# A change to a kernel

A Trainium2 kernel in Tile. Each change is traced through the code before it is run; then its result is given, and at the end why.

## The inputs

From the reference program:

~~~python
D_MODEL = 1024
BATCH = 1
SEQ = 512
DEPTH = 1
ATT_HEADS = 8
ATT_HEAD_DIM = 64
IDX_HEADS = 8
IDX_DIM = 64
TOPK_MAX = 256
Q_BLOCK = 128
ML_HEADS = 4
ML_HEAD_DIM = 128
ML_CHUNK = 64
CONV_WIDTH = 4
D_FF = 4 * D_MODEL
PLE_DIM = 256
ROPE_THETA = 10000.0
LN_EPS = 1e-5
DEEPNORM_ALPHA = (2.0 * DEPTH) ** 0.25
DEEPNORM_BETA = (8.0 * DEPTH) ** -0.25
IDX_W_SCALE = (IDX_HEADS ** -0.5) * (IDX_DIM ** -0.5)
ATT_W = ATT_HEADS * ATT_HEAD_DIM
IDX_QW = IDX_HEADS * IDX_DIM
ML_W = ML_HEADS * ML_HEAD_DIM
SPLIT_SPEC = (
    ('att_q', ATT_W), ('att_k', ATT_HEAD_DIM), ('att_v', ATT_HEAD_DIM),
    ('idx_q', IDX_QW), ('idx_k', IDX_DIM), ('idx_w', IDX_HEADS),
    ('ml_q', ML_W), ('ml_k', ML_W), ('ml_v', ML_W),
    ('ml_i', ML_HEADS), ('ml_f', ML_HEADS), ('ml_o', ML_W),
    ('gate_a', D_MODEL), ('gate_b', D_MODEL),
)
SPLIT_NAMES = tuple(n for n, _ in SPLIT_SPEC)
SPLIT_OFFSETS = tuple(int(o) for o in np.cumsum([w for _, w in SPLIT_SPEC])[:-1])
def setup_inputs(seed: int = 0) -> dict:
    key = jax.random.key(seed)
    ks = jax.random.split(key, 24)
    f32 = jnp.float32
    nrm = lambda k, shape, scale: jax.random.normal(k, shape, f32) * scale
    offsets = jax.random.randint(ks[2], (BATCH,), 0, 4096, dtype=jnp.int32)
    positions = offsets[:, None] + jnp.arange(SEQ, dtype=jnp.int32)[None, :]
    b_f = jnp.broadcast_to(jnp.linspace(3.0, 6.0, ML_HEADS, dtype=f32), (DEPTH, ML_HEADS))
    return {
        'x': nrm(ks[0], (BATCH, SEQ, D_MODEL), 1.0),
        'p': nrm(ks[1], (DEPTH, BATCH, SEQ, PLE_DIM), 1.0),
        'positions': positions,
        'w_in': nrm(ks[3], (DEPTH, D_MODEL, W_IN_COLS), D_MODEL ** -0.5),
        'conv_w': nrm(ks[4], (DEPTH, CONV_WIDTH, 2 * ML_W), CONV_WIDTH ** -0.5),
        'conv_b': nrm(ks[5], (DEPTH, 2 * ML_W), 0.01),
        'b_igate': nrm(ks[6], (DEPTH, ML_HEADS), 0.1),
        'b_fgate': b_f + nrm(ks[7], (DEPTH, ML_HEADS), 0.1),
        'ml_norm_g': 1.0 + nrm(ks[8], (DEPTH, ML_W), 0.02),
        'w_up_a': nrm(ks[9], (DEPTH, ATT_W, D_MODEL), ATT_W ** -0.5),
        'w_up_b': nrm(ks[10], (DEPTH, ML_W, D_MODEL), ML_W ** -0.5),
        'w_out': nrm(ks[11], (DEPTH, D_MODEL, D_MODEL), D_MODEL ** -0.5 * DEEPNORM_BETA),
        'ln1_g': 1.0 + nrm(ks[12], (DEPTH, D_MODEL), 0.02),
        'ln1_b': nrm(ks[13], (DEPTH, D_MODEL), 0.02),
        'w_ff1': nrm(ks[14], (DEPTH, D_MODEL, D_FF), D_MODEL ** -0.5),
        'w_ff2': nrm(ks[15], (DEPTH, D_FF, D_MODEL), D_FF ** -0.5 * DEEPNORM_BETA),
        'w_ple_gate': nrm(ks[16], (DEPTH, D_MODEL, D_MODEL), D_MODEL ** -0.5),
        'w_ple_proj': nrm(ks[17], (DEPTH, PLE_DIM, D_MODEL), PLE_DIM ** -0.5 * DEEPNORM_BETA),
        'ln2_g': 1.0 + nrm(ks[18], (DEPTH, D_MODEL), 0.02),
        'ln2_b': nrm(ks[19], (DEPTH, D_MODEL), 0.02),
    }
def setup_inputs(seed=0):
    import zlib
    import numpy as np
    out = dict(_drawn_inputs(seed))
    spreads = {}
    factors = {'conv_b': 8.0,
     'b_igate': 64.0,
     'ml_norm_g': 74.622,
     'ln1_g': 2.835,
     'ln2_g': 24.499,
     'ln2_b': 24.0,
     'ln1_b': 6.823,
     'w_up_a': 3.895}
    for name, (base, spread) in spreads.items():
        noise = np.random.default_rng([zlib.crc32(name.encode()), seed]).standard_normal(out[name].shape)
        drawn = base * np.exp(spread * noise) if base else spread * noise
        out[name] = __import__('jax').numpy.asarray(drawn.astype(out[name].dtype))
    for name, factor in factors.items():
        out[name] = (out[name] * factor).astype(out[name].dtype)
    return out
~~~

## The kernel

This version passes the check below. Parts that the changes do not touch are left out, as marked.

~~~python
from contextlib import ExitStack
import concourse.bass as bass
import concourse.tile as tile
from concourse import mybir
from concourse._compat import with_exitstack
F32 = mybir.dt.float32
F32R = mybir.dt.float32r
I32 = mybir.dt.int32
AF = mybir.ActivationFunctionType
OP = mybir.AluOpType
PSUM = bass.MemoryType.PSUM
P = 128
S = 512
D = 1024
NT = S // P
KD = D // P
HEADS = 8
HD = 64
ML_H = 4
ML_D = 128
DFF = 4096
PLE = 256
TOPK = 128
ALPHA = 2.0 ** 0.25
EPS = 1e-5
IDX_W = (8 ** -0.5) * (64 ** -0.5)
NEG_CAUSAL = -3.0e38
NEG_TAKEN = -3.3e38
MASKED = -1.0e30
C_AQ, C_AK, C_AV, C_IQ, C_IK, C_IW = 0, 512, 576, 640, 1152, 1216
C_MQ, C_MK, C_MV, C_MI, C_MF, C_MO, C_GA, C_GB = 1224, 1736, 2248, 2760, 2764, 2768, 3280, 4304
KV = ((C_AK, 128), (C_IK, 72), (C_MI, 2 * ML_H))
PI_LO = 3.1415925
TWO_PI = 6.283185307179586
C1 = 6.28125
C2 = 0.0019350051879882812
C3 = TWO_PI - C1 - C2
MAGIC = 12582912.0
INV_FREQ = (
# ... lines 40 to 43 left out
def f(ap):
    return ap.bitcast(F32)
@with_exitstack
def block_kernel(ctx: ExitStack, tc: tile.TileContext, t, out):
    nc = tc.nc
    te, ve, se, ge, sy = nc.tensor, nc.vector, nc.scalar, nc.gpsimd, nc.sync
# ... lines 50 to 52 left out
    def pool(name, bufs=1, **kw):
        return tc.alloc_tile_pool(name=name, bufs=bufs, **kw)
    def open_pool(name, side=None, space=None, reuse="tile"):
        kw = {}
        if side:
            kw["side"] = side
        if space:
            kw["space"] = space
        cm = tc.tile_pool(name=name, bufs=1, reuse_waits=reuse, **kw)
        p = cm.__enter__()
        return p, (lambda: cm.__exit__(None, None, None))
    ps_pool, close_ps = open_pool("ps", space=PSUM)
    def acc(name):
        return ps_pool.tile([P, 512], F32, tag="acc", bufs=3, name=name)
    def aux(name):
        return ps_pool.tile([P, 512], F32, tag="aux", bufs=1, name=name)
    def misc(name):
        return ps_pool.tile([P, 512], F32, tag="misc", bufs=4, name=name)
    const, close_const = open_pool("const", side="left")
    gpool, close_g = open_pool("g", side="left")
    ypool, close_y = open_pool("y", side="left")
    xpool, close_x = open_pool("xT", side="left")
    wpool, close_w = open_pool("w1", side="left")
    rawpool, close_raw = open_pool("raw", side="right")
    big, close_big = open_pool("big", side="right")
    att, close_att = open_pool("att", side="right")
    gplaces = []
    def gtile(name, dtype=F32R, n=None):
        if n is None:
            n = len(gplaces) % 4
            gplaces.append(n)
        return gpool.tile([P, 4, S], dtype, tag=f"g{n}", bufs=1, name=name)
    def split(src, hi, lo, lo_eng=None, copy=None):
        (copy or se.copy)(hi, src)
        low(lo_eng or ve, lo, src, hi)
    def low(eng, lo, src, hi):
        if eng is not ge:
            return eng.tensor_sub(lo, src, f(hi))
        w = src.shape[-1]
        for j in range(src.shape[1]):
            for c in range(0, w, 256):
                o = slice(c, min(c + 256, w))
                eng.tensor_sub(lo[:, j][..., o], src[:, j][..., o], f(hi[:, j][..., o]))
    def raw_tile(shape, name):
        return rawpool.tile(shape, F32, tag="wr", bufs=3, name=name)
    def load_w(src, a, b, name, lo_eng=None, off=0):
        raw = raw_tile([P, a, b], name + "r")
        if isinstance(src, list):
            c = 0
            for s_ in src:
                sy.dma_start(raw[:, :, c:c + s_.shape[-1]], s_)
                c += s_.shape[-1]
        else:
            sy.dma_start(raw, src)
        hi, lo = (wpool.tile([P, 1088], F32R, tag="w" + x, bufs=3, name=name + x)[:, off:off + a * b]
                  .rearrange("p (a b) -> p a b", a=a) for x in "hl")
        se.copy(hi, raw)
        n = max(1, a // 4)
        for k in range(0, a, n):
            (lo_eng or ge).tensor_sub(lo[:, k:k + n], raw[:, k:k + n], f(hi[:, k:k + n]))
        return hi, lo
    def chunked(src):
        return src.rearrange("(k p) c -> p k c", p=P)
    def mm3(ps, sh, sl, mh, ml, first, last, **kw):
        te.matmul(ps, sh, mh, start=first, stop=False, **kw)
        te.matmul(ps, sh, ml, start=False, stop=False, **kw)
        return te.matmul(ps, sl, mh, start=False, stop=last, **kw)
    def transpose4(dst, src, k0):
        for k in range(4):
            t_ = te.transpose(dst[:, k * P:(k + 1) * P], src[:, (k0 + k) * P:(k0 + k + 1) * P], ident)
        return t_
    warm = att.tile([P, 2 * P], F32R, tag="t1", bufs=1, name="warm")
    ve.memset(f(warm), 0.0)
    idle = aux("idle")
    for _ in range(20):
        te.matmul(idle[:, 0:2 * P], warm[:, 0:P], warm, start=True, stop=True)
    ident = const.tile([P, P], F32, name="ident")
    ge.memset(ident, 1.0)
    ge.affine_select(out=ident, in_=ident, compare_op=OP.is_equal, fill=0.0, base=0,
                     pattern=[[-1, P]], channel_multiplier=1)
    bias0 = const.tile([P, P], F32, name="bias0")
    ge.memset(bias0, 0.0)
    ge.affine_select(out=bias0, in_=bias0, compare_op=OP.is_ge, fill=MASKED, base=0,
                     pattern=[[-1, P]], channel_multiplier=1)
    mhalf = const.tile([P, 16], F32, name="mhalf")
    ve.memset(mhalf, -0.5)
    yaHL = ypool.tile([P, 8, S], F32R, tag="y", name="yaHL")
    yaH, yaL = yaHL[:, 0:4], yaHL[:, 4:8]
    xH = xpool.tile([P, KD, S], F32R, name="xH")
    xL = xpool.tile([P, KD, S], F32R, name="xL")
    def columns(kk, cols, name, lo_eng=None):
        rows = w_in[kk * 256:(kk + 1) * 256]
        return load_w([chunked(rows[:, c0:c0 + n]) for c0, n in cols], 2, sum(c[1] for c in cols), name + "w", lo_eng)
    passed = []
    def form_a(cols, name, lo_eng=None, first=0, bank=acc):
        width = sum(c[1] for c in cols)
        banks = {i: (aux if i == 0 else bank)(name + str(i)) for i in range(first, NT)}
        for kk in range(4):
            wh, wl = columns(kk, cols, name, lo_eng)
            for i in banks:
                for k in range(2):
                    kg = kk * 2 + k
                    mm = mm3(banks[i][:, :width], xH[:, kg, i * P:(i + 1) * P], xL[:, kg, i * P:(i + 1) * P],
                        wh[:, k, :], wl[:, k, :], kg == 0, kg == KD - 1)
            passed.append(mm)
        return banks
    xrs = big.tile([P, KD, S], F32, tag="big", bufs=1, name="xrs")
    kvw = {}
    def take(k):
        if k % 2 == 0:
            if k % 4 == 0:
                kvr.append(att.tile([P, 4, 208], F32, tag="pr", bufs=3, name="kvr"))
            raw = kvr[-1][:, k % 4:k % 4 + 2]
            (sy if k else se).dma_start(raw, t["w_kv"][:, k:k + 2])
            kvw[k // 2] = (raw, *(wpool.tile([P, 1088], F32R, tag="w" + x, bufs=3, name="kvw" + x)[:, :416]
                                  .rearrange("p (a b) -> p a b", a=2) for x in "hl"))
        sy.dma_start(xrs[:, k], t["xt"][:, k])
        if k == 0:
            se.activation(att.tile([P, P], F32, tag="t2", bufs=2, name="none"), f(warm[:, 0:P]), AF.Sin)
        split(xrs[:, k], xH[:, k], xL[:, k])
        if k % 2 == 0:
            split(*kvw[k // 2], ge, ve.tensor_copy if k == 0 else None)
    kvr = []
    pfs = const.tile([P, NT + 32], F32, name="pfs")
    ge.dma_start(pfs, t["pos_freq"])
    pos_i, invf = pfs[:, 0:NT].bitcast(I32), pfs[:, NT:]
    for k in range(KD):
        take(k)
    b1 = [(misc if i else aux)("kv") for i in range(NT)]
    for k in range(KD):
        wh, wl = (w[:, k % 2] for w in kvw[k // 2][1:])
        for kind in range(3):
            for i in range(NT):
                te.matmul(b1[i][:, :208], (xH, xL, xH)[kind][:, k, i * P:(i + 1) * P], (wh, wh, wl)[kind],
                          start=k == 0 and kind == 0, stop=k == KD - 1 and kind == 2)
    def swapped(ap, n):
        a = ap.ap
        return bass.AP(tensor=ap.tensor, offset=ap.offset + 32, ap=[list(a[0]), [64, n], [-32, 2], [1, 32]])
    def rope(ps, i, n, dst, eng):
        t1 = att.tile([P, n, 2, 32], F32, tag="t1", bufs=1, name="t1")
        t2 = att.tile([P, n, 2, 32], F32, tag="t2", bufs=2, name="t2")
        c = cosd[:, i].rearrange("p a b -> p (a b)")
        ve.tensor_mul(t1.rearrange("p n a b -> p n (a b)"), ps.rearrange("p (n d) -> p n d", n=n),
                      c[:, None, :].to_broadcast([P, n, 64]))
        ve.tensor_mul(t2, swapped(ps, n), sind[:, i][:, None].to_broadcast([P, n, 2, 32]))
        d0, d1 = dst[:, :, 0, :], dst[:, :, 1, :]
        m = 4 if eng is ge else n
        for k in range(0, n, m):
            eng.tensor_add(d0[:, k:k + m], t1[:, k:k + m].rearrange("p n a b -> p n (a b)"),
                           t2[:, k:k + m].rearrange("p n a b -> p n (a b)"))
        se.copy(d1, d0)
    def stacks(src, n, name, tag, bufs):
        st = att.tile([P, n, P], F32R, tag=tag, bufs=bufs, name=name)
        for g in range(n // 4):
            ps = misc(name + "p")
            transpose4(ps, src.rearrange("p n a b -> p (n a b)"), g * 4)
            v = ps.rearrange("p (h q) -> p h q", h=4)
            o = st[:, g * 4:g * 4 + 4, :]
            se.copy(o, v)
            ve.tensor_sub(o[64:128], v[64:128], f(o[64:128]))
        return st
    kiH = att.tile([P, S], F32R, name="kiH")
    kiL = att.tile([P, S], F32R, name="kiL")
    kaH = att.tile([P, S], F32R, name="kaH")
    kaL = att.tile([P, S], F32R, name="kaL")
    vHL = att.tile([P, NT, P], F32R, name="vHL")
    vH0 = att.tile([P, NT, P], F32R, name="vH0")
    ge.memset(f(vH0), 0.0)
    wi = const.tile([P, NT, HEADS], F32, name="wi")
    ifp = xpool.tile([P, NT, P], F32, tag="grow", name="ifp")
    ge.memset(ifp, 0.0)
    for i in range(NT):
        se.copy(ifp[:, i, 0:64].rearrange("p (a b) -> p a b", a=2)[:, :, 0:ML_H],
                b1[i][:, 200:208].rearrange("p (a b) -> p a b", a=2))
    cosd = const.tile([P, NT, 2, 32], F32, name="cosd")
    sind = const.tile([P, NT, 2, 32], F32, name="sind")
    pos_f = const.tile([P, NT], F32, name="pos_f")
    ve.tensor_copy(pos_f, pos_i)
    ang = att.tile([P, NT, 32], F32, tag="t1", bufs=1, name="ang")
    ve.tensor_mul(ang, pos_f[:, :, None].to_broadcast([P, NT, 32]), invf[:, None, :].to_broadcast([P, NT, 32]))
    kq = att.tile([P, 2, NT * 32], F32, tag="t2", bufs=2, name="kq")
    rr = att.tile([P, 2, NT * 32], F32, tag="rl", bufs=2, name="rr")
    ang = ang.rearrange("p i c -> p (i c)")
    for which in range(2):
        ve.tensor_scalar(kq[:, which], ang, 1.0 / TWO_PI, 0.25 * which, op0=OP.mult, op1=OP.add)
    ve.tensor_scalar(kq, kq, MAGIC, MAGIC, op0=OP.add, op1=OP.subtract)
    ve.scalar_tensor_tensor(rr, kq, -C1, ang[:, None, :].to_broadcast([P, 2, NT * 32]), op0=OP.mult, op1=OP.add)
    ve.scalar_tensor_tensor(rr, kq, -C2, rr, op0=OP.mult, op1=OP.add)
    ve.scalar_tensor_tensor(rr, kq, -C3, rr, op0=OP.mult, op1=OP.add)
    ve.tensor_scalar(rr[:, 1], rr[:, 1], TWO_PI / 4, None, op0=OP.add)
    ve.tensor_scalar(kq, rr, TWO_PI / 2, -TWO_PI, op0=OP.is_gt, op1=OP.mult)
    ve.tensor_add(rr, rr, kq)
    ve.tensor_scalar(kq, rr, -TWO_PI / 2, TWO_PI, op0=OP.is_lt, op1=OP.mult)
    ve.tensor_add(rr, rr, kq)
    ve.tensor_scalar(rr, rr, -PI_LO, PI_LO, op0=OP.max, op1=OP.min)
    sin_, cos_ = (rr[:, which].rearrange("p (i c) -> p i c", i=NT) for which in range(2))
    se.activation(sind[:, :, 1, :], sin_, AF.Sin)
    ve.tensor_scalar(sind[:, :, 0, :], sind[:, :, 1, :], -1.0, None, op0=OP.mult)
    se.activation(cosd[:, :, 0, :], cos_, AF.Sin)
    ve.tensor_copy(cosd[:, :, 1, :], cosd[:, :, 0, :])
    cwb = const.tile([P, 5, 8], F32, name="cwb")
    sy.dma_start(cwb, t["conv"])
    cw, cb = cwb[:, 0:4], cwb[:, 4]
    b3 = form_a([(C_IQ, 512)], "iq", first=1)
    for i in range(NT):
        ve.tensor_scalar(wi[:, i, :], b1[i][:, 192:200], IDX_W, None, op0=OP.mult)
        ps = misc("kp")
        for n, o in enumerate((128, 0)):
            k2 = att.tile([P, 1, 2, 64], F32, tag="k2", bufs=8, name="k2")
            rope(b1[i][:, o:o + 64], i, 1, k2, ve)
            with tc.issue_after(passed[2].ins):
                te.transpose(ps[:, n * P:(n + 1) * P], k2.rearrange("p n a b -> p (n a b)"), ident)
        split(ps[:, 0:P], kiH[:, i * P:(i + 1) * P], kiL[:, i * P:(i + 1) * P])
# ... lines 266 to 268 left out
    aqq = big.tile([P, 2, NT, S], F32, tag="big", bufs=1, name="aqq")
# ... lines 270 to 273 left out
    for i in range(1, NT):
# ... lines 275 to 278 left out
        sc = att.tile([P, n], F32, name=f"sc{i}")
        for h in range(HEADS):
# ... lines 281 to 283 left out
            rl = att.tile([P, S], F32, tag="rl", bufs=2, name="rl")[:, :n]
            se.activation(rl, ps[:, :n], AF.Relu)
            if h == 0:
                ve.tensor_scalar(sc, rl, wi[:, i, h:h + 1], None, op0=OP.mult)
            else:
                ve.scalar_tensor_tensor(sc, rl, wi[:, i, h:h + 1], sc, op0=OP.mult, op1=OP.add)
        ge.affine_select(out=sc[:, i * P:], in_=sc[:, i * P:], compare_op=OP.is_ge, fill=NEG_CAUSAL, base=0,
                         pattern=[[-1, P]], channel_multiplier=1)
        scores[i] = sc
    def choose(i):
        sc = scores[i]
        for r in range(TOPK // 8):
            m8 = att.tile([P, 16], F32, tag="m8", bufs=4, name="m8")[:, 0:8]
            ve.max(m8, sc)
            ve.match_replace(out=sc, in_to_replace=m8, in_values=sc, imm_value=NEG_TAKEN)
        ve.tensor_scalar(sc, sc, NEG_TAKEN, MASKED, op0=OP.not_equal, op1=OP.mult)
        biases[i] = sc
    bi = const.tile([ML_H, 1], F32, name="bi")
    bf = const.tile([ML_H, 1], F32, name="bf")
    am = xpool.tile([ML_H, S], F32, name="am")
    amHL = xpool.tile([36, S], F32R, name="amHL")
    cols = xpool.tile([P, NT, 16], F32, name="cols")
    sel = xpool.tile([36, ML_H, P], F32R, name="sel")
    def row_gates():
# ... lines 308 to 312 left out
        zf = att.tile([ML_H, S], F32, tag="rl", bufs=2, name="zf")
        l1 = att.tile([ML_H, S], F32, tag="rl", bufs=2, name="l1")
        bb = att.tile([ML_H, S], F32, tag="t1", bufs=1, name="bb")
        ve.tensor_scalar(zf, pif[32:32 + ML_H], bf, None, op0=OP.add)
        ve.scalar_tensor_tensor(l1, zf, -1.0, zf, op0=OP.mult, op1=OP.max)
        se.activation(l1, l1, AF.Exp, scale=-1.0)
        se.activation(l1, l1, AF.Ln, bias=1.0)
        ve.scalar_tensor_tensor(zf, zf, 0.0, l1, op0=OP.min, op1=OP.subtract)
        ve.memset(l1, 0.0)
        ve.tensor_tensor_scan(bb, zf, l1, 0.0, op0=OP.add, op1=OP.add)
        ve.scalar_tensor_tensor(zf, pif[:ML_H], bi, bb, op0=OP.add, op1=OP.subtract)
        ve.tensor_tensor_scan(am, zf, l1, 0.0, op0=OP.max, op1=OP.max)
        ve.tensor_add(bb, bb, am)
        se.activation(bb, bb, AF.Exp, scale=-1.0)
        ve.tensor_scalar(am, am, -1.0, None, op0=OP.mult)
        ge.memset(f(amHL), 0.0)
        se.copy(amHL[0:ML_H], am)
        ve.tensor_sub(amHL[32:36], am, f(amHL[0:ML_H]))
        pc = misc("pc")
        for i in range(NT):
            te.transpose(pc[:, i * 8:i * 8 + 4], zf[:, i * P:(i + 1) * P], ident[:ML_H, :ML_H])
            te.transpose(pc[:, i * 8 + 4:i * 8 + 8], bb[:, i * P:(i + 1) * P], ident[:ML_H, :ML_H])
        ve.tensor_copy(cols[:, :, 0:8], pc[:, :32].rearrange("p (i c) -> p i c", c=8))
        ge.memset(f(sel), 0.0)
        for base in (0, -32):
            ge.affine_select(out=sel, in_=f(sel), compare_op=OP.not_equal, fill=1.0, base=base,
                             pattern=[[-1, ML_H], [0, P]], channel_multiplier=1)
    gates, pairs = {}, {}
    def gate(d, which):
        c0 = (C_GA, C_GB)[which] + d * P
        wh, wl = load_w(chunked(w_in[:, c0:c0 + P]), KD, P, "wg")
        pg = acc("pg")
        for k in range(KD):
            mm3(pg, wh[:, k, :], wl[:, k, :], xH[:, k, :], xL[:, k, :], k == 0, k == KD - 1)
        if d % 2 == 0 and which == 0:
            pairs[d // 2] = gtile("th", F32)
        th = pairs[d // 2][:, d % 2 * 2 + which]
        se.activation(th, pg, AF.Tanh, scale=0.5)
        gates[d, which] = th
    dense = [(d, which) for d in range(KD) for which in range(2)]
    def scores_of(i, g):
        n = (i + 1) * P
        prs = []
        st8 = att.tile([P, 3, 4], F32, tag="st8", bufs=4, name="st8")
        for par in range(2):
            pr = att.tile([P, 2, S], F32, tag="pr", bufs=3, name="pr")
            for hh in range(2):
# ... lines 360 to 364 left out
                sm = att.tile([P, S], F32, tag="sm", bufs=2, name="sm")[:, :n]
                ve.tensor_tensor_reduce(out=sm, in0=ps[:, :n], in1=biases[i], op0=OP.add, op1=OP.min,
                                        scale=-0.125, scalar=3.0e38, accum_out=st8[:, 0, c:c + 1])
                se.activation(pr[:, hh, :n], sm, AF.Exp, bias=st8[:, 0, c:c + 1], scale=-1.0,
                              accum_out=st8[:, 1, c:c + 1])
            ve.reciprocal(st8[:, 2, par * 2:par * 2 + 2], st8[:, 1, par * 2:par * 2 + 2])
# ... lines 371 to 375 left out
    def values_of(i, g, prs):
        yps = aux("yps")
        for j in range(i + 1):
# ... lines 379 to 381 left out
            pH = att.tile([P, 4 * P], F32R, tag="ptH", bufs=2, name="ptH")
            pL = att.tile([P, 4 * P], F32R, tag="ptL", bufs=2, name="ptL")
# ... lines 384 to 386 left out
        up_ = att.tile([64, 4 * P], F32, tag="sm", bufs=2, name="yup")
        ys = att.tile([P, 2, P], F32, tag="ysum", bufs=1, name="ysum")
# ... lines 389 to 403 left out
    def queries(i, eng=ge):
        q2 = q2s[i % 2]
        rope(aq[:, i, :], i, HEADS, q2, eng)
        qs.append(stacks(q2, HEADS, "qa", "qs", 2))
    def cell_inputs(half):
        if half == 0:
            va = big.tile([P, NT, ML_H, 2, 130], F32R, tag="big", bufs=1, name="va")
# ... lines 411 to 416 left out
        for kk in range(2):
            wh, wl = load_w(chunked(w_in[kk * 512:(kk + 1) * 512, c0:c0 + 256]), 4, 256, "mvw", off=16)
            for i in range(NT):
                for k in range(4):
# ... lines 421 to 431 left out
    def fill(n):
        for _ in range(n):
            if todo:
                gate(*todo.pop(0))
            elif values:
                next(values.pop(0))
# ... lines 438 to 456 left out
    og = ml.tile([P, NT, 512], F32, name="og")
    grow = xpool.tile([P, 512], F32, tag="grow", name="grow")
    gd = t["ml_norm_g"]
    sy.dma_start(grow, bass.AP(tensor=gd.tensor, offset=gd.offset, ap=[[0, P], [1, 512]]))
    def output_gate():
        b6 = form_a([(C_MO, 512)], "mo")
        for i in range(NT):
            se.activation(og[:, i, :], b6[i], AF.Tanh, scale=0.5)
        for i in range(NT):
            ve.scalar_tensor_tensor(og[:, i, :], og[:, i, :], 1.0, grow, op0=OP.add, op1=OP.mult)
    def conv_silu(c, name):
        wh, wl = load_w(chunked(w_in[:, C_MQ + c * P:C_MQ + (c + 1) * P]), KD, P, name)
        ps = acc(name + "c")
        for k in range(KD):
            mm3(ps, wh[:, k, :], wl[:, k, :], xH[:, k, :], xL[:, k, :], k == 0, k == KD - 1)
        a = ml.tile([P, S], F32, tag="cva", bufs=2, name="cva")
        se.activation(a, ps, AF.Identity, bias=cb[:, c:c + 1], scale=cw[:, 3, c:c + 1])
        for sh in range(1, 4):
            ve.scalar_tensor_tensor(a[:, sh:], ps[:, :S - sh], cw[:, 3 - sh, c:c + 1], a[:, sh:],
                                    op0=OP.mult, op1=OP.add)
        th = ml.tile([P, S], F32, tag="cvt", bufs=2, name="cvt")
        se.activation(th, a, AF.Tanh, scale=0.5)
        ve.scalar_tensor_tensor(a, th, 1.0, a, op0=OP.add, op1=OP.mult)
        hi = ml.tile([P, S], F32R, tag=name + "h", bufs=2, name=name + "h")
        lo = ml.tile([P, S], F32R, tag=name + "l", bufs=2, name=name + "l")
        split(a, hi, lo)
        return hi, lo
    def cell_weights(h, qk):
        (qh, ql), (kh, kl) = qk
        nab = aux("nab")
        te.matmul(nab, sel[:, h, :], amHL, start=True, stop=True)
        ws = []
        for j in range(NT):
# ... lines 490 to 492 left out
            e = ml.tile([P, S], F32, tag="e", bufs=4, name="e")[:, :n]
            se.activation(e, nab[:, j * P:], AF.Exp, bias=cols[:, j, h:h + 1])
            ge.affine_select(out=e[:, :P], in_=e[:, :P], compare_op=OP.is_ge, fill=0.0, base=0,
                             pattern=[[1, P]], channel_multiplier=-1)
            ve.scalar_tensor_tensor(e, ps[:, :n], 0.25 * ML_D ** -0.5, e, op0=OP.mult, op1=OP.mult)
            wh = ml.tile([P, n], F32R, tag=f"wH{j}", bufs=1, name="wH")
            wl = ml.tile([P, n], F32R, tag=f"wL{j}", bufs=1, name="wL")
# ... lines 500 to 504 left out
    def cell_values(h, ws):
        sm = ml.tile([P, NT, 8], F32, tag="smm", bufs=2, name="smm")
        mvv = ml.tile([P, NT, 2], F32, tag="mvv", bufs=2, name="mvv")
        hn = ml.tile([P, NT, 130], F32, tag="hn", bufs=4, name="hn")
        for i in range(NT):
# ... lines 510 to 516 left out
            st6 = ml.tile([P, 6], F32, tag="st6", bufs=3, name="st6")
            ve.bn_stats(st6, hn[:, i, 0:P])
            ve.bn_aggr(mvv[:, i, :], st6)
        ve.scalar_tensor_tensor(sm[:, :, 1], hn[:, :, P], -1.0, hn[:, :, P], op0=OP.mult, op1=OP.max)
        ve.tensor_max(sm[:, :, 1], sm[:, :, 1], cols[:, :, 4 + h])
        ve.reciprocal(sm[:, :, 2], sm[:, :, 1])
        ve.tensor_mul(sm[:, :, 3], mvv[:, :, 1], sm[:, :, 2])
        ve.tensor_mul(sm[:, :, 3], sm[:, :, 3], sm[:, :, 2])
        ve.tensor_scalar(sm[:, :, 3], sm[:, :, 3], EPS, None, op0=OP.add)
        ge.tensor_tensor(out=sm[:, :, 4], in0=sm[:, :, 3], in1=mhalf[:, 0:NT], op=OP.pow)
        ve.tensor_mul(sm[:, :, 5], sm[:, :, 4], sm[:, :, 2])
        for i in range(NT):
            ve.tensor_scalar(hn[:, i, 0:P], hn[:, i, 0:P], mvv[:, i, 0:1], sm[:, i, 5:6], op0=OP.subtract, op1=OP.mult)
        hns[h] = hn
    def cell_out(h):
        hn = hns[h]
        ve.tensor_mul(hn[:, :, 0:P], hn[:, :, 0:P], og[:, :, h * P:(h + 1) * P])
        ps = misc("ybp")
        for i in range(NT):
            te.transpose(ps[:, i * P:(i + 1) * P], hn[:, i, 0:P], ident)
        ys = ml.tile([P, S], F32, tag="cvt", bufs=2, name="ybs")
        se.activation(ys, ps, AF.Copy, scale=0.5)
        split(ys, ybH[:, h], ybL[:, h])
    def up(d, which, yH, yL):
        uh, ul = load_w(chunked(t[("w_up_a", "w_up_b")[which]][0][:, d * P:(d + 1) * P]), 4, P, "wu")
        pu = acc("pu")
        for k in range(4):
            mm3(pu, uh[:, k, :], ul[:, k, :], yH[:, k, :], yL[:, k, :], k == 0, k == 3)
        m = gates[d, which]
        ve.scalar_tensor_tensor(m, m, 1.0, pu, op0=OP.add, op1=OP.mult)
    qk = [(conv_silu(0, "mq"), conv_silu(4, "mk"))]
    for h in range(ML_H):
# ... lines 549 to 565 left out
    def place(name, shape, dtype, n=None, pl=None):
        if n is None:
            n = len(places) % 4
            places.append(n)
        return (pl or w2).tile(shape, dtype, tag=f"w8{n}", bufs=1, name=name)
    half_loads = []
    def load_half(src, k, hh, name, lo_eng=None, pl=None, n=None):
        raw = raw_tile([P, 2, 512], name + "r")
        half_loads.append(sy.dma_start(raw, chunked(src[k * 256:(k + 1) * 256, hh * 512:(hh + 1) * 512])))
        w = place(name, [P, 2, 2, 512], F32R, n, pl)
        split(raw, w[:, 0], w[:, 1], lo_eng)
        return w[:, 0], w[:, 1]
    mpool, close_m = open_pool("m", side="right")
    ms = []
    w_out = t["w_out"][0]
    wo = [[]]
    for d in range(0, KD, 2):
        sums = []
        for e in (d, d + 1):
            up(e, 1, ybH, ybL)
            m = mpool.tile([P, S], F32, tag="m", bufs=4, name="m")
# ... lines 587 to 589 left out
        for e, m in enumerate(sums):
            mh, ml_ = both[:, 2 * e], both[:, 2 * e + 1]
            se.activation(mh, m, AF.Copy, scale=0.5)
            ve.scalar_tensor_tensor(ml_, m, 0.5, f(mh), op0=OP.mult, op1=OP.subtract)
            ms.append((mh, ml_))
        for k in ((), (0,), (1,), (2, 3))[d // 2]:
# ... lines 596 to 601 left out
    r = hpool.tile([P, NT, D], F32, name="r")
# ... lines 603 to 605 left out
    for n in (A11, A12, S4, S1, S2, S1, S3, A22, S3):
        for kind in ((hcH, hcL) if n not in (S1, S3) else (hcL,) if n in hcH else (hcH,)):
            kind[n] = hcp.tile([P, 4, 256], F32R, name=f"hc{n}{'HL'[kind is hcL]}")
# ... lines 609 to 612 left out
    def row(name, pl):
        a = t[name]
        tl = pl.tile([P, D], F32, name=name + "row")
        se.dma_start(tl, bass.AP(tensor=a.tensor, offset=a.offset, ap=[[0, P], [1, D]]))
        return tl
    g1, be1 = row("ln1_g", ln), row("ln1_b", ln)
    norm, normed = [], []
    def layer_norm(pl, src, dst, g, b, done=None, pieces=2, cut=D):
        st = pl.tile([P, pieces, 6], F32, tag="lst", bufs=2, name="lst")
# ... lines 622 to 624 left out
        ag = pl.tile([P, 6], F32, tag="lag", bufs=2, name="lag")
# ... lines 626 to 628 left out
        if cut < D:
            ve.tensor_scalar(ag[:, 4:5], ag[:, 0:1], -1.0, None, op0=OP.mult)
            ge.tensor_mul(ag[:, 5:6], ag[:, 4:5], ag[:, 3:4])
            c = slice(cut, D)
            se.activation(src[:, c], src[:, c], AF.Identity, bias=ag[:, 5:6], scale=ag[:, 3:4])
            ge.tensor_mul(src[:, c], src[:, c], g[:, c])
            ge.tensor_add(dst[:, c], src[:, c], b[:, c])
        for c in (slice(0, min(cut, 512)), slice(512, cut)):
            if c.stop > c.start:
                ve.scalar_tensor_tensor(src[:, c], src[:, c], ag[:, 0:1], g[:, c], op0=OP.subtract, op1=OP.mult)
                normed[:] = [ve.scalar_tensor_tensor(dst[:, c], src[:, c], ag[:, 3:4], b[:, c], op0=OP.mult, op1=OP.add)]
                if done:
                    done(c)
# ... lines 642 to 644 left out
    def half_product(ps, sh, sl, ws):
        for k, (wh, wl) in enumerate(ws):
            mm = mm3(ps, sh(k), sl(k), wh, wl, k == 0, k == len(ws) - 1)
        return mm
    def blocks(ws):
        return [(wh[:, k, :], wl[:, k, :]) for wh, wl in ws for k in range(2)]
    hb = [hbp.tile([P, 4, 256], F32, name=f"hb{kk}") for kk in range(2)]
    turned = []
    def h_factors(i):
        o = slice(i % 2 * P, i % 2 * P + P)
        def put(n, ps):
            split(ps.rearrange("p (k q) -> p k q", k=4), hcH[n][:, :, o], hcL[n][:, :, o])
        ps = [misc("hps0"), misc("hps1")]
# ... lines 658 to 664 left out
        a22 = ln.tile([P, 512], F32, tag="a22", bufs=1, name="a22")
# ... lines 666 to 678 left out
    pwd = dpool.tile([P, NT, D], F32, name="pwd")
    def ple_inputs():
        prw = ln.tile([P, 2, S], F32, name="prw")
        sy.dma_start(prw, t["pt"])
        pT = place("pT", [P, 2, 2, S], F32R, 0)
        pTH, pTL = pT[:, 0], pT[:, 1]
        split(prw, pTH, pTL)
        wp = [load_half(t["w_ple_proj"][0], 0, hh, "wp", (ge, ve)[hh], None, 3 - hh) for hh in range(2)]
        return pTH, pTL, wp
    w_ff1, w_ff2 = t["w_ff1"][0], t["w_ff2"][0]
    loads = []
    def queued(engine, op, *args, **kw):
        if engine in order_of:
            with tc.issue_after(order_of[engine].ins):
                order_of[engine] = getattr(engine, op)(*args, **kw)
        else:
            order_of[engine] = getattr(engine, op)(*args, **kw)
    order_of = {}
    with tc.issue_after(half_loads[-1].ins):
        for i in range(NT):
            sy.dma_start(r[:, i, :], x_d[i * P:(i + 1) * P, :])
    wo.append([load_half(w_out, k, 1, "wo", ve, wb) for k in range(4)])
    def out_projection(i, hh):
        c, tok = slice(hh * 512, (hh + 1) * 512), slice(i * P, (i + 1) * P)
        ps = acc("po")
        half_product(ps, lambda d: ms[d][0][:, tok], lambda d: ms[d][1][:, tok], blocks(wo[hh]))
        ve.scalar_tensor_tensor(r[:, i, c], r[:, i, c], ALPHA, ps, op0=OP.mult, op1=OP.add)
    def first_norm(i):
        layer_norm(ln, r[:, i, :], r[:, i, :], g1, be1)
# ... lines 708 to 720 left out
    def w1_rows(t, w):
        c = groups[t] * 1024 + w[1] * 512
        return w_ff1[w[0] * 512:(w[0] + 1) * 512, c:c + 512].rearrange("(k p) c -> p k c", p=P)
    def w1_load(t, w, issue=None):
# ... lines 725 to 727 left out
        if w == B21:
            tl = pools[e].tile([P, 4, 512], F32, tag=f"x{e}", bufs=1, name="w1q")
# ... lines 730 to 734 left out
        elif loads:
            with tc.issue_after(loads[-1].ins):
                loads.append(sy.dma_start(tl, w1_rows(t, w)))
        else:
# ... lines 739 to 741 left out
    def w1_factor(t, n):
        tl = w1q[t, W1_OF[n]]
        hi, lo = (pools[1].tile([P, 4, 512], F32R, tag="w1" + x, bufs=2, name="w1" + x) for x in "hl")
        for k in (slice(0, 2), slice(2, 4)):
            queued(se, "copy", hi[:, k], tl[:, k])
            queued(ve, "tensor_sub", lo[:, k], tl[:, k], f(hi[:, k]))
            if n in W1_ADD:
                ge.dma_start(out=tl[:, k], in_=w1_rows(t, W1_ADD[n])[:, k], accum_op=OP.add)
        if n == P6:
            for k in (slice(0, 2), slice(2, 4)):
                queued(ve, "tensor_add", w1q[t, B21][:, k], w1q[t, B21][:, k], tl[:, k])
        return hi, lo
    w1_load(0, B11)
    out_projection(NT - 1, 1)
# ... lines 756 to 761 left out
    def ple_projection(i, hh):
        ps = acc("ppw")
        tok = slice(i * P, (i + 1) * P)
        projected[:] = [half_product(ps, lambda k: pTH[:, k, tok], lambda k: pTL[:, k, tok], blocks(wp[hh:hh + 1]))]
        if i == 0:
            pwss.append(gtile("pws", F32))
        pws = pwss[hh][:, i]
        stored[:] = [se.copy(pws, ps)]
        sy.dma_start(pwd[:, i, hh * 512:(hh + 1) * 512], pws)
# ... lines 771 to 773 left out
    w1_load(0, B22)
    with tc.issue_after(normed[0].ins), tc.issue_after(stored[0].ins):
        w1 = w1_factor(0, P1)
    ge.memset(pools[1].tile([P, 48], F32, name="off"), 0.0)
    for _ in range(2):
        ple_projection(*todo.pop(0))
    with tc.issue_after(projected[0].ins):
        h_factors(NT - 1)
    with tc.issue_after(turned[0].ins):
        for _ in range(2):
            ple_projection(*todo.pop(0))
# ... lines 785 to 787 left out
    GROUPS = 4
    spilled = {g: dpool.tile([P, 2, 2, 4, 256], F32, name=f"spill{g}") for g in (2, 3)}
    C = {(i, j): pools[0].tile([P, 4, 256], F32, name=f"c{i}{j}") for i in range(2) for j in range(2)}
    sets = [[acc("pf"), acc("pf")], [acc("pf"), aux("pf")], [misc("pf"), misc("pf")], [misc("pf"), misc("pf")]]
    HALF = {P1: A11, P2: A12, P3: S4, P4: A22, P5: S1, P6: S2, P7: S3}
    def w1_banks(t, n):
        e = t % 2 * 3
        return sets[{P1: e, P6: e, P2: 3 - e if t else 1, P5: 1}.get(n, 2)]
    mms = []
    def ff1(t, n, ws):
        hi, lo = ws
        ah, al = hcH[HALF[n]], hcL[HALF[n]]
        for kinds in (((hi, ah), (hi, al)), ((lo, ah),)):
            for b in range(4):
                ps = w1_banks(t, n)[b // 2][:, b % 2 * 256:b % 2 * 256 + 256]
                def product():
                    for w, a in kinds:
                        for k in range(4):
                            fresh = n not in (P6, P4) and w is hi and a is ah and k == 0 and b % 2 == 0
                            mm = te.matmul(ps, w[:, k, b * P:(b + 1) * P], a[:, k], start=fresh, stop=w is lo and k == 3,
                                           skip_group_check=True)
                    mms.append(mm)
                if mms:
                    with tc.issue_after(mms[-1].ins):
                        product()
                else:
                    product()
    def act(g, i, j):
        queued(se, "activation", C[i, j], C[i, j], AF.Relu)
        queued(se, "activation", views[g, j][:, i], C[i, j], AF.Square)
    def last_act(t):
        queued(ve, "scalar_tensor_tensor", views[groups[t], 1][:, 1], C[1, 1], 0.0, C[1, 1], op0=OP.max, op1=OP.mult)
    def ff1_sums(t, n):
        g = groups[t]
        def each(engine, op, c, *args, **kw):
            for b in range(2):
                o = C[c][:, 2 * b:2 * b + 2]
                ps = w1_banks(t, n)[b].rearrange("p (a b) -> p a b", a=2)
                queued(engine, op, o, *(x if x is not None else ps if y else o for x, y in args), **kw)
        def copy(c):
            each(se, "copy", c, (None, True))
        def add(c):
            each(ve, "tensor_add", c, (None, False), (None, True))
        def sub(c):
            each(ve, "tensor_sub", c, (None, False), (None, True))
# ... lines 833 to 856 left out
    def rows_of(g, w):
        return ff2_rows[w[0], g, :, :, w[1] * 512:(w[1] + 1) * 512]
    def load(g, w, issue=None):
        if g < GROUPS:
            shape = [P, 4, 512]
            if w == B21:
                tl = tail.tile(shape, F32, tag=f"b21{g % 2}", bufs=1, name="b")
            else:
                tl = place("b", shape, F32, 1 - g % 2 if w == B11 else 2 + g % 2)
            if issue:
                issue(tl, rows_of(g, w))
            else:
                loads.append(sy.dma_start(tl, rows_of(g, w)))
            quarters[g, w] = tl
    def add(g, tl, w):
        return ge.dma_start(out=tl, in_=rows_of(g, w), accum_op=OP.add)
    def factor(pl, src, kind, width, bufs=1, own=None):
        shape = [P, 4, width]
        hi, lo = own or (pl.tile(shape, F32R, tag=kind + x, bufs=bufs, name=kind + x) for x in "hl")
        split(src, hi, lo)
        return hi, lo
    acts = {}
    def group_acts(g, which=(0, 1)):
        for c in which:
            acts[g, c] = gtile("uLH"[0:3:c + 1], F32, 2 * (g % 2) + c)
            views[g, c] = acts[g, c].rearrange("p (a b) (c q) -> p a (b c) q", a=2, c=2)
    views, quarters = {}, {}
    seq = [(t_, n) for t_ in range(len(groups)) for n in ((P1, P3, P2) if t_ else (P1, P2, P3)) + (P5, P7, P6, P4)]
    for k, (t_, n) in enumerate(seq):
# ... lines 886 to 905 left out
        elif n == P6:
            w1_load(t_ + 2, B11)
            if t_ > 1:
                with tc.issue_after(loads[-1].ins):
                    load(t_ - 2, B11)
        elif n == P4:
# ... lines 912 to 915 left out
        elif n == P5 and t_ == 3:
            xa = pools[1].tile([P, 2, 4, 256], F32R, tag="x1", bufs=1, name="xa")
            begun_a = factor(None, views[0, 0][:, 0], "a", 256, own=(xa[:, 0], xa[:, 1]))
        ff1(t_, n, w1)
        w1 = nxt
# ... lines 921 to 923 left out
    def load_acts(g, c):
        if g in spilled:
            group_acts(g, (c,))
            sy.dma_start(views[g, c], spilled[g][:, c])
# ... lines 928 to 932 left out
    def factor_of(src, kind, width):
        hi, lo = (late.tile([P, 4, width], F32R, tag=kind + x, bufs=2, name=kind + x) for x in "hl")
        queued(se, "copy", hi, src)
        queued(ve, "tensor_sub", lo, src, f(hi))
        return hi, lo
    def parts_of(d, e):
        g = 2 * d + e
        return ([views[g, 0][:, k] for k in range(2)] + [views[g, 1][:, k] for k in range(2)]
                + [quarters.get((g, w)) for w in (B11, B22, B21)] + [both.get(g)])
    def operands(d, n, e):
        g = 2 * d + e
        if n == P1:
            both[g] = late.tile([P, 4, 256], F32, tag=f"s{e}", bufs=1, name="s")
# ... lines 946 to 966 left out
        return ops
    def sum_of(which, d, e, engine=ve):
        a11, a21, a12, a22, b11, b22, b21, sums = parts_of(d, e)
        o, x, y = {"S1": (sums, a21, a22), "S2": (sums, sums, a11), "S3": (a21, a11, a21), "S4": (a12, a12, sums),
                   "T4": (b21, b21, b11)}[which]
        queued(engine, "tensor_sub" if which < "S4" else "tensor_add", o, x, y)
        if which == "T4":
            load(2 * d + e + 2, B11)
    AHEAD = {(0, P1, 0): ["S1", 0, 0]}
    BEHIND = {(0, P5, 0): ["S2", 0, 0], (0, P1, 1): ["S1", 0, 1], (0, P2, 0): ["S4", 0, 0], (0, P2, 1): ["S2", 0, 1],
# ... lines 977 to 980 left out
    banks, before = {}, []
# ... lines 982 to 989 left out
    def ff2(d, n, e, ops):
        (wh, wl), (ah, al) = ops
        fresh = e == 0 and (d == 0 if n in (P1, P6) else n in (P5, P2, P4, P7))
        for s, kind in ((0, 0), (0, 1), (1, 0), (1, 1), (0, 2), (1, 2)):
            tok = slice(s * P, (s + 1) * P)
            def product():
                for q in range(4):
                    mm = te.matmul(banks[n, s], (al if kind == 1 else ah)[:, q, tok], (wl if kind == 2 else wh)[:, q],
                                   start=fresh and kind == 0 and q == 0, stop=kind == 2 and q == 3, skip_group_check=True)
                before.append(mm)
            if before:
                with tc.issue_after(before[-1].ins):
                    product()
            else:
                product()
    def into(i, c, ps, first=False, minus=False):
        rs = r[:, i, c * 512:(c + 1) * 512]
        if first:
            queued(ve, "scalar_tensor_tensor", rs, rs, ALPHA, ps, op0=OP.mult, op1=OP.add)
        else:
            queued(ve, "tensor_sub" if minus else "tensor_add", rs, rs, ps)
# ... lines 1011 to 1036 left out
    def load_raw(hh, k):
        raw = raw_tile([P, 2, 512], "wpgr")
        with tc.issue_after(loads[-1].ins):
            loads.append(sy.dma_start(raw, chunked(w_pg[k * 256:(k + 1) * 256, hh * 512:(hh + 1) * 512])))
        return raw
    def load_gate(hh, k):
        n = hh * 4 + k
        raw = raws.pop(0) if raws else load_raw(hh, k)
        shape = [P, 2, 2, 512]
        if n < 2:
            w = tail.tile(shape, F32R, name=f"wpg{n}")
        elif n < 6:
            w = place("wpg", shape, F32R, (2, 3, 1, 0)[n - 2])
        elif n == 6:
            w = tail.tile(shape, F32R, tag="b210", bufs=1, name="wpg")
        else:
            w = gtile("wpg", F32R, 1).rearrange("p (a b) c -> p a b c", a=2)
        queued(se, "copy", w[:, 0], raw)
        eng = ge if n in (2, 3, 5, 7) else ve
        for j in range(2):
            for o in (slice(0, 256), slice(256, 512)) if eng is ge else (slice(0, 512),):
                queued(eng, "tensor_sub", w[:, 1, j, o], raw[:, j, o], f(w[:, 0, j, o]))
        wg[hh] += blocks([(w[:, 0], w[:, 1])])
    def gate_inputs(i):
        tok = slice(i * P, (i + 1) * P)
        for kk in range(2):
            ps = acc("rps")
            transpose4(ps, r[:, i, :], kk * 4)
            v = ps.rearrange("p (k q) -> p k q", k=4)
            hi = rH[:, kk * 4:kk * 4 + 4, tok]
            queued(se, "copy", hi, v)
            ve.tensor_sub(rL[:, kk * 4:kk * 4 + 4, tok], v, f(hi))
    EARLY = P5, P3
    RAW_STEPS = (0, P3, 1), (0, P6, 1), (1, P2, 0), (1, P2, 1)
    GATE_STEPS = (0, P7, 1), (1, P3, 1), (1, P7, 1), (1, P4, 0)
    ops = operands(*steps[0])
    for k, (d, n, e) in enumerate(steps):
# ... lines 1074 to 1081 left out
        if k == 1:
# ... lines 1083 to 1087 left out
            rH = tail.tile([P, KD, S], F32R, name="rH")
            rL = tail.tile([P, KD, S], F32R, name="rL")
            e16 = tail.tile([P, 2, 512], F32, name="e16")
# ... lines 1091 to 1115 left out
    def gated(i, c, ps):
        th = end.tile([P, S], F32, tag="th", bufs=2, name="th2")[:, :c.stop - c.start]
        se.activation(th, ps, AF.Tanh, scale=0.5)
        ve.scalar_tensor_tensor(pw[i][:, c], th, 1.0, pw[i][:, c], op0=OP.add, op1=OP.mult)
        ve.scalar_tensor_tensor(r[:, i, c], pw[i][:, c], 0.5, r[:, i, c], op0=OP.mult, op1=OP.add)
    def gate_product(i, hh, parts=1):
        tok, n = slice(i * P, (i + 1) * P), 512 // parts
        for q in range(parts):
            c = slice(q * n, (q + 1) * n)
            ps = misc("pg2")[:, :n]
            half_product(ps, lambda k: rH[:, k, tok], lambda k: rL[:, k, tok], [(wh[:, c], wl[:, c]) for wh, wl in wg[hh]])
            gated(i, slice(hh * 512 + q * n, hh * 512 + (q + 1) * n), ps)
    def second_norm(i, **kw):
        tok = slice(i * P, (i + 1) * P)
        layer_norm(end, r[:, i, :], pw[i], g2, be2, lambda c: sy.dma_start(out_d[tok, c], pw[i][:, c]), **kw)
# ... lines 1131 to 1152 left out
_INS = ["x", "p", "positions", "w_in", "conv_w", "conv_b", "b_igate", "b_fgate", "ml_norm_g", "w_up_a", "w_up_b",
        "w_out", "ln1_g", "ln1_b", "w_ff1", "w_ff2", "w_ple_gate", "w_ple_proj", "ln2_g", "ln2_b"]
def kernel(**inputs):
# ... lines 1156 to 1163 left out
    orders = {
# ... lines 1165 to 1167 left out
        "pos_freq": np.concatenate([arrays["in_positions"].reshape(NT, P).T.copy().view(np.float32),
                                    np.tile(np.array(INV_FREQ, dtype=np.uint32).view(np.float32), (P, 1))], 1),
# ... lines 1170 to 1173 left out
    for name in _INS + [*orders]:
        a = arrays[f"in_{name}"]
        t[name] = nc.dram_tensor(f"in_{name}", a.shape, mybir.dt.from_np(a.dtype), kind="ExternalInput").ap()
    out = nc.dram_tensor("out", (1, S, D), F32, kind="ExternalOutput").ap()
# ... lines 1178 to 1182 left out
~~~

## The check

Each version is built for the chip and then run in the instruction-level simulator with its race detector on. The run must end, and the outputs must be finite and agree with the reference within bounds. A version can fail by a data race, a semaphore race, a deadlock, NaN or inf, wrong values, a read of memory that it has not written, or a refusal by the build. The simulator fills memory that was never written with NaN and refuses most reads of bytes that still belong to an earlier tile. Tile gives a tile its slot at its first write; tiles of one tag take their slots in the order in which the code first writes them, while other ready work may be reordered; a deadlock over slots is found when the kernel is built. The race detector takes semaphore waits and drains, with what follows from them, as order. Queue order serves between TensorE's matmuls and transposes, except in the row-tile case below; on another engine it does not order a compute instruction's write after an earlier compute instruction's read, whatever the distance. It also counts as data races, when nothing orders them, two engines on one PSUM bank and 32-partition quadrant, reads included; two matmuls from different row tiles of one tiling mode into one bank and quadrant; and two Pool instructions in which different Q7 cores both read or both write the same 16 partitions, the cores being counted from each operand's start partition. A wait on an engine's compute instruction covers its earlier compute instructions. Most reads of SBUF or PSUM bytes last written under another tensor's name are refused, padding included.

## Change 1, to the kernel above

~~~diff
--- before.py
+++ after.py
@@ -84,7 +84,7 @@
         return gpool.tile([P, 4, S], dtype, tag=f"g{n}", bufs=1, name=name)
     def split(src, hi, lo, lo_eng=None, copy=None):
         (copy or se.copy)(hi, src)
-        low(lo_eng or ve, lo, src, hi)
+        return low(lo_eng or ve, lo, src, hi)
     def low(eng, lo, src, hi):
         if eng is not ge:
             return eng.tensor_sub(lo, src, f(hi))
@@ -95,8 +95,8 @@
                 eng.tensor_sub(lo[:, j][..., o], src[:, j][..., o], f(hi[:, j][..., o]))
     def raw_tile(shape, name):
         return rawpool.tile(shape, F32, tag="wr", bufs=3, name=name)
-    def load_w(src, a, b, name, lo_eng=None, off=0):
-        raw = raw_tile([P, a, b], name + "r")
+    def load_w(src, a, b, name, lo_eng=None, off=0, raw=None):
+        raw = raw or raw_tile([P, a, b], name + "r")
         if isinstance(src, list):
             c = 0
             for s_ in src:
@@ -158,6 +158,8 @@
         return banks
     xrs = big.tile([P, KD, S], F32, tag="big", bufs=1, name="xrs")
     kvw = {}
+    pfs = const.tile([P, NT + 32], F32, name="pfs")
+    se.dma_start(pfs, t["pos_freq"])
     def take(k):
         if k % 2 == 0:
             if k % 4 == 0:
@@ -173,9 +175,33 @@
         if k % 2 == 0:
             split(*kvw[k // 2], ge, ve.tensor_copy if k == 0 else None)
     kvr = []
-    pfs = const.tile([P, NT + 32], F32, name="pfs")
-    ge.dma_start(pfs, t["pos_freq"])
     pos_i, invf = pfs[:, 0:NT].bitcast(I32), pfs[:, NT:]
+    cosd = const.tile([P, NT, 2, 32], F32, name="cosd")
+    sind = const.tile([P, NT, 2, 32], F32, name="sind")
+    pos_f = const.tile([P, NT], F32, name="pos_f")
+    ve.tensor_copy(pos_f, pos_i)
+    ang = att.tile([P, NT, 32], F32, tag="t1", bufs=1, name="ang")
+    ve.tensor_mul(ang, pos_f[:, :, None].to_broadcast([P, NT, 32]), invf[:, None, :].to_broadcast([P, NT, 32]))
+    kq = att.tile([P, 2, NT * 32], F32, tag="t2", bufs=2, name="kq")
+    rr = att.tile([P, 2, NT * 32], F32, tag="rl", bufs=2, name="rr")
+    ang = ang.rearrange("p i c -> p (i c)")
+    for which in range(2):
+        ve.tensor_scalar(kq[:, which], ang, 1.0 / TWO_PI, 0.25 * which, op0=OP.mult, op1=OP.add)
+    ve.tensor_scalar(kq, kq, MAGIC, MAGIC, op0=OP.add, op1=OP.subtract)
+    ve.scalar_tensor_tensor(rr, kq, -C1, ang[:, None, :].to_broadcast([P, 2, NT * 32]), op0=OP.mult, op1=OP.add)
+    ve.scalar_tensor_tensor(rr, kq, -C2, rr, op0=OP.mult, op1=OP.add)
+    ve.scalar_tensor_tensor(rr, kq, -C3, rr, op0=OP.mult, op1=OP.add)
+    ve.tensor_scalar(rr[:, 1], rr[:, 1], TWO_PI / 4, None, op0=OP.add)
+    ve.tensor_scalar(kq, rr, TWO_PI / 2, -TWO_PI, op0=OP.is_gt, op1=OP.mult)
+    ve.tensor_add(rr, rr, kq)
+    ve.tensor_scalar(kq, rr, -TWO_PI / 2, TWO_PI, op0=OP.is_lt, op1=OP.mult)
+    ve.tensor_add(rr, rr, kq)
+    ve.tensor_scalar(rr, rr, -PI_LO, PI_LO, op0=OP.max, op1=OP.min)
+    sin_, cos_ = (rr[:, which].rearrange("p (i c) -> p i c", i=NT) for which in range(2))
+    se.activation(sind[:, :, 1, :], sin_, AF.Sin)
+    ve.tensor_scalar(sind[:, :, 0, :], sind[:, :, 1, :], -1.0, None, op0=OP.mult)
+    se.activation(cosd[:, :, 0, :], cos_, AF.Sin)
+    ve.tensor_copy(cosd[:, :, 1, :], cosd[:, :, 0, :])
     for k in range(KD):
         take(k)
     b1 = [(misc if i else aux)("kv") for i in range(NT)]
@@ -224,32 +250,6 @@
     for i in range(NT):
         se.copy(ifp[:, i, 0:64].rearrange("p (a b) -> p a b", a=2)[:, :, 0:ML_H],
                 b1[i][:, 200:208].rearrange("p (a b) -> p a b", a=2))
-    cosd = const.tile([P, NT, 2, 32], F32, name="cosd")
-    sind = const.tile([P, NT, 2, 32], F32, name="sind")
-    pos_f = const.tile([P, NT], F32, name="pos_f")
-    ve.tensor_copy(pos_f, pos_i)
-    ang = att.tile([P, NT, 32], F32, tag="t1", bufs=1, name="ang")
-    ve.tensor_mul(ang, pos_f[:, :, None].to_broadcast([P, NT, 32]), invf[:, None, :].to_broadcast([P, NT, 32]))
-    kq = att.tile([P, 2, NT * 32], F32, tag="t2", bufs=2, name="kq")
-    rr = att.tile([P, 2, NT * 32], F32, tag="rl", bufs=2, name="rr")
-    ang = ang.rearrange("p i c -> p (i c)")
-    for which in range(2):
-        ve.tensor_scalar(kq[:, which], ang, 1.0 / TWO_PI, 0.25 * which, op0=OP.mult, op1=OP.add)
-    ve.tensor_scalar(kq, kq, MAGIC, MAGIC, op0=OP.add, op1=OP.subtract)
-    ve.scalar_tensor_tensor(rr, kq, -C1, ang[:, None, :].to_broadcast([P, 2, NT * 32]), op0=OP.mult, op1=OP.add)
-    ve.scalar_tensor_tensor(rr, kq, -C2, rr, op0=OP.mult, op1=OP.add)
-    ve.scalar_tensor_tensor(rr, kq, -C3, rr, op0=OP.mult, op1=OP.add)
-    ve.tensor_scalar(rr[:, 1], rr[:, 1], TWO_PI / 4, None, op0=OP.add)
-    ve.tensor_scalar(kq, rr, TWO_PI / 2, -TWO_PI, op0=OP.is_gt, op1=OP.mult)
-    ve.tensor_add(rr, rr, kq)
-    ve.tensor_scalar(kq, rr, -TWO_PI / 2, TWO_PI, op0=OP.is_lt, op1=OP.mult)
-    ve.tensor_add(rr, rr, kq)
-    ve.tensor_scalar(rr, rr, -PI_LO, PI_LO, op0=OP.max, op1=OP.min)
-    sin_, cos_ = (rr[:, which].rearrange("p (i c) -> p i c", i=NT) for which in range(2))
-    se.activation(sind[:, :, 1, :], sin_, AF.Sin)
-    ve.tensor_scalar(sind[:, :, 0, :], sind[:, :, 1, :], -1.0, None, op0=OP.mult)
-    se.activation(cosd[:, :, 0, :], cos_, AF.Sin)
-    ve.tensor_copy(cosd[:, :, 1, :], cosd[:, :, 0, :])
     cwb = const.tile([P, 5, 8], F32, name="cwb")
     sy.dma_start(cwb, t["conv"])
     cw, cb = cwb[:, 0:4], cwb[:, 4]
@@ -319,7 +319,7 @@
         se.activation(l1, l1, AF.Ln, bias=1.0)
         ve.scalar_tensor_tensor(zf, zf, 0.0, l1, op0=OP.min, op1=OP.subtract)
         ve.memset(l1, 0.0)
-        ve.tensor_tensor_scan(bb, zf, l1, 0.0, op0=OP.add, op1=OP.add)
+        wait = ve.tensor_tensor_scan(bb, zf, l1, 0.0, op0=OP.add, op1=OP.add)
         ve.scalar_tensor_tensor(zf, pif[:ML_H], bi, bb, op0=OP.add, op1=OP.subtract)
         ve.tensor_tensor_scan(am, zf, l1, 0.0, op0=OP.max, op1=OP.max)
         ve.tensor_add(bb, bb, am)
@@ -333,7 +333,8 @@
             te.transpose(pc[:, i * 8:i * 8 + 4], zf[:, i * P:(i + 1) * P], ident[:ML_H, :ML_H])
             te.transpose(pc[:, i * 8 + 4:i * 8 + 8], bb[:, i * P:(i + 1) * P], ident[:ML_H, :ML_H])
         ve.tensor_copy(cols[:, :, 0:8], pc[:, :32].rearrange("p (i c) -> p i c", c=8))
-        ge.memset(f(sel), 0.0)
+        with tc.issue_after(wait.ins):
+            ge.memset(f(sel), 0.0)
         for base in (0, -32):
             ge.affine_select(out=sel, in_=f(sel), compare_op=OP.not_equal, fill=1.0, base=base,
                              pattern=[[-1, ML_H], [0, P]], channel_multiplier=1)
@@ -538,7 +539,8 @@
         se.activation(ys, ps, AF.Copy, scale=0.5)
         split(ys, ybH[:, h], ybL[:, h])
     def up(d, which, yH, yL):
-        uh, ul = load_w(chunked(t[("w_up_a", "w_up_b")[which]][0][:, d * P:(d + 1) * P]), 4, P, "wu")
+        raw = mpool.tile([P, 4, P], F32, tag="wur", bufs=4, name="wur") if which else None
+        uh, ul = load_w(chunked(t[("w_up_a", "w_up_b")[which]][0][:, d * P:(d + 1) * P]), 4, P, "wu", raw=raw)
         pu = acc("pu")
         for k in range(4):
             mm3(pu, uh[:, k, :], ul[:, k, :], yH[:, k, :], yL[:, k, :], k == 0, k == 3)
~~~

### Trace

1. The hunks, in order.
- H1: `split` returns the result of `low`. No instruction changes.
- H2: `load_w` gains `raw=None`, used as `raw = raw or raw_tile(...)`. This touches tag `wr`.
- H3, H4: the `pfs` load moves ahead of `take` and changes queue from `ge` to `se`.
- H4, H5: the cos/sin block moves from after the `ifp` copies to before `for k in range(KD): take(k)`. It touches `cosd`, `sind` and `pos_f` in `const`, and in `att` the tags `t1` (bufs=1, `ang`), `t2` (bufs=2, `kq`) and `rl` (bufs=2, `rr`).
- H6, H7: the scan is named `wait`, and `ge.memset(f(sel), 0.0)` goes under `tc.issue_after(wait.ins)`.
- H8: `up` with `which` = 1 takes its raw tile from `mpool`, tag `wur`, bufs=4, shape [P, 4, P] F32.

2. H1. The printed callers discard the value. With `eng is ge` it is None. The instruction stream is the same as before.

3. H3, H4, the `pfs` load. Is the copy legal on the Scalar queue? `pfs` is F32 and `pos_freq` is built with `.view(np.float32)`, so no cast is involved. The Trainium skill, DMA: Bandwidth & Descriptors, allows plain copies from ACT and ties only cast and accumulate to GpSimd. Each row is 36 × 4 = 144 B. The first reader, `ve.tensor_copy(pos_f, pos_i)`, follows the load in the trace and reads the same tile, so it waits on the load's completion. The Scalar neighbour is `se.dma_start(raw, t["w_kv"][:, 0:2])` at k = 0, which writes other bytes.

4. Tag `t1` in the passing version, one slot. The tiles in code order are `warm`, `ang`, the `t1` tiles of `rope`, and `bb`. The accessors of `warm` are:
- `ve.memset(f(warm), 0.0)`, the first write;
- 20 × `te.matmul(idle[:, 0:2 * P], warm[:, 0:P], warm, ...)`;
- in `take(0)`: `se.activation(att.tile([P, P], F32, tag="t2", bufs=2, name="none"), f(warm[:, 0:P]), AF.Sin)`.

All three were traced before `ang` was written. That activation needed only a `t2` slot, and `none` was the first tile of that tag. It ran, `warm` was released, and `ang` took the slot.

5. Tag `t1` after the move. `ve.tensor_mul(ang, ...)` is now traced before `take(0)`. The release of `warm` depends on all of its accessors, including the later-traced `none` activation. So the first write of `ang` needs that activation to finish. Taken alone this is not a cycle: other ready work may be reordered, and the activation's input was written by the memset. The question is whether the activation itself can still start.

6. Tag `t2` after the move, two slots. The first writes in code order are now:
- `kq`, by `ve.tensor_scalar(kq[:, which], ang, 1.0 / TWO_PI, ...)` with which = 0;
- `none`, by the activation in `take(0)`;
- the `t2` tiles of `rope`.

Does the second slot let `none` go first? The slot count would allow it, since `kq` and `none` together need two slots. But tiles of one tag are first written in the order in which the code writes them. `kq` now stands before `none`, so the activation cannot be scheduled before the first write of `kq`. In the passing version the order was `none` and then `kq`, which placed no such condition on the activation.

7. The chain, link by link.
- The first write of `kq` reads `ang`, so it needs `ve.tensor_mul(ang, ...)`.
- That multiply is the first write of `ang` and needs the only `t1` slot, held by `warm`.
- `warm` is released only after `se.activation(none, f(warm[:, 0:P]), AF.Sin)`.
- That activation is the first write of `none` and must follow the first write of `kq` (step 6).

The four links return to their start. Does any printed line cut one? `bufs=1` is written on both `warm` and `ang`, both come from `att`, and both carry `tag="t1"`. The `if k == 0:` branch in `take` is unchanged by the diff. `kq` and `none` both carry `tag="t2"` in `att`. None of these lines lies in an omitted part, and none depends on data or timing. The result is a cycle over slots, the kind that is found when the kernel is built.

8. The rest of the moved block. `rr` is the first tile of tag `rl` in both versions, and the later `rl`, `zf` and `l1` tiles follow it as before. `sind` and `cosd` are written in full, both halves, before `rope` reads them. The removed copy of the block held no waits of its own, because it read only `pfs` and its own tiles. The arithmetic is identical, so the values would match if the block ran.

9. H6, H7. `wait.ins` is a Vector instruction and the memset runs on GpSimd. `issue_after` adds an edge only from instructions traced on the engine of `ins`, so this memset gets none. Even with an edge there would be no cycle, since the scan reads `zf` and `l1` and not `sel`. The two `affine_select` calls still read `sel` after the memset through the tile's own dependency. `row_gates` is partly left out, and the omitted lines precede these.

10. H8, the name `mpool`. `up` looks it up at call time. The printed call with `which` = 1 is `up(e, 1, ybH, ybL)`, after `mpool, close_m = open_pool("m", side="right")`. With `which` = 0 the conditional gives None without touching the name, and `raw_tile` serves as before.

11. H8, slots and shapes. The trips are d = 0 (e = 0, 1), d = 2 (e = 2, 3), d = 4 (e = 4, 5) and d = 6 (e = 6, 7), eight tiles on four slots. The fifth tile, e = 4, needs the release of one of the first four, such as e = 0. That tile's readers are `se.copy(hi, raw)` and four `tensor_sub` calls (a = 4, n = 1), all traced earlier. The last, e = 7, needs an earlier tile's release in the same way. The shape [128, 4, 128] equals `[P, a, b]`, and `sy.dma_start(raw, src)` fills it before those reads.

12. H8, space and truth value. Each tile is 4 × 128 × 4 = 2048 B per partition, so the growth is 8192 B in `mpool`. The total cannot be formed, because not all the pools live at that point are opened and closed in printed lines. `raw or raw_tile(...)` now takes the truth value of a tile, and the Trainium skill does not say how a tile answers that. Both points remain unresolved, and the verdict does not rest on them.

13. Weighing. The cycle of step 7 follows from printed lines and the stated tag-order rule, holds on every schedule, and blocks the opening instructions of the kernel. The possible refusals of step 12, space in `mpool` or the truth test, are only possible and are not shown by any line. A truth-test error would arise during tracing, ahead of scheduling. Races and wrong values need a run, which the build would not reach. The forecast is a deadlock over slots among `warm`, `ang`, `kq` and `none`, reported at build.

Verdict before the run: it deadlocks (chance of passing: 10 in 100).

### Result

The version deadlocked.

~~~text
DeadlockException: Deadlock detected!
Tile ang_125 (needed by I-126, InstTensorTensor from kernel.py::184) is waiting for a slot of tag 't1' of pool 'att' (bufs=1); all of that tag's slots are held by warm_82.
Tile grow_2518 (needed by I-2519, InstDMACopy from kernel.py::461) is waiting for a slot of tag 'grow' (without tag= or offset=, a tile's tag is its name) of pool 'xT' (bufs=1); all of that tag's slots are held by ifp_305.
Tile aq0_742 (needed by I-753, InstMatmult from kernel.py::117) is waiting for a slot of tag 'aux' of pool 'ps' (bufs=1); all of that tag's slots are held by kv_197.
Tile aq1_743 (needed by I-759, InstMatmult from kernel.py::117) is waiting for a slot of tag 'acc' of pool 'ps' (bufs=3); all of that tag's slots are held by iq1_313, iq2_314, iq3_315.
Tile aqwh_841 (needed by I-843, InstTensorCopy from kernel.py::109) is waiting for a slot of tag 'wh' of pool 'w1' (bufs=3); all of that tag's slots are held by aqwh_748, aqwh_779, aqwh_810.
Tile wgr_1152 (needed by I-1153, InstDMACopy from kernel.py::106) is waiting for a slot of tag 'wr' of pool 'raw' (bufs=3); all of that tag's slots are held by aqwr_839, wgr_870, wgr_906.
If the tiles on a line above must be live at the same time, raise bufs= for their tag or give some of them another tag.
  line 1180, in kernel: with tile.TileContext(nc, schedule_with_timeline_sim=True) as tc:
~~~

## Trying a fix

Step 7 found this: `ang_125`, needed by I-126, waits for tag `t1` (bufs=1), held by `warm_82`. The remaining lines name later tiles queued behind it. A repair must place the `none` activation before `kq`'s first write, as before the change; moving it needs no extra slot.

~~~diff
--- before.py
+++ after.py
@@ -170,6 +170,4 @@
                                   .rearrange("p (a b) -> p a b", a=2) for x in "hl"))
         sy.dma_start(xrs[:, k], t["xt"][:, k])
-        if k == 0:
-            se.activation(att.tile([P, P], F32, tag="t2", bufs=2, name="none"), f(warm[:, 0:P]), AF.Sin)
         split(xrs[:, k], xH[:, k], xL[:, k])
         if k % 2 == 0:
@@ -180,4 +178,5 @@
     sind = const.tile([P, NT, 2, 32], F32, name="sind")
     pos_f = const.tile([P, NT], F32, name="pos_f")
+    se.activation(att.tile([P, P], F32, tag="t2", bufs=2, name="none"), f(warm[:, 0:P]), AF.Sin)
     ve.tensor_copy(pos_f, pos_i)
     ang = att.tile([P, NT, 32], F32, tag="t1", bufs=1, name="ang")
~~~

The activation now needs only `warm` and the first `t2` slot, so `warm` can be released, `ang` takes `t1` and `kq` the second `t2` slot. The orders within `t1`, `t2` and `rl` are again those of the passing version, with no added bytes. The remaining risk is a second slot cycle that the first one hid. It is not shown by a printed line, so a pass is likely. Chance of passing: 86 in 100.

The patched version passed the check.

The pass confirms that moving the activation removes the cycle, with the early cos/sin block, the `pfs` queue and the `wur` tiles kept; the patched version was not run on a chip. It cures the fault and gives up no part of the change. "A repair must place the `none` activation before `kq`'s first write" is too strong: a tag of its own for `none` would also break the cycle. That the remaining waits were downstream, in part a guess at left-out lines, fits the pass.

## Why change 1 failed

The rule that decides the case is the check's: "tiles of one tag take their slots in the order in which the code first writes them". A free second slot in `t2` therefore does not let the activation pass `kq`. In the kernel before the change, the activation stood in `take(0)` ahead of both `ang` and `kq`, so it waited for neither. On a chip nothing happens, since the exception comes during the build.

On a chip. The build stops while the instructions are being ordered, so no program exists and nothing reaches a chip.

The trace in hindsight. Steps 6 and 7 decided it. The message confirms the `t1` link and does not print the `t2` link; the passing patch, which changes only where the activation is traced, bears the cycle out. It puts the activation ahead of both `ang` and `kq`, so it does not test the `t2` link apart from the rest; that link rests on the order rule. Step 8 is wrong that the removed copy of the block held no waits of its own: its first write of `ang` needed the `t1` slot of `warm`, as step 4 says, and that wait moved with the block. Step 12 left two doubts. The deadlock arose at scheduling, so tracing got past `raw or raw_tile(...)`. The patched version keeps that line and the `wur` tiles, 4 × 2048 = 8192 B per partition, and passes, so neither the truth test nor the space in `mpool` is a fault under this check. It also keeps the `pfs` load on `se` and the `tc.issue_after(wait.ins)` block of steps 3 and 9.

To carry over. When a block of code is moved earlier, list for each pool tag it uses the new order of first writes, and check that the last reader of a `bufs=1` slot's previous tile still stands before the new tile. If that reader itself writes a tile of another tag now queued behind a tile of the moved block that depends on the new tile, the slots form a cycle.
